# A change to a kernel

A Trainium2 kernel in Tile. Each change is traced through the code before it is run; then its result is given, and at the end why.

## The inputs

From the reference program:

~~~python
D_MODEL = 1024
BATCH = 1
SEQ = 512
DEPTH = 1
D_MIX = D_MODEL
ATTN_WIDTH = D_MIX // 2
HEAD_DIM = 64
N_HEADS = ATTN_WIDTH // HEAD_DIM
CONV_WIDTH = D_MIX - ATTN_WIDTH
CONV_GROUPS = CONV_WIDTH // HEAD_DIM
CONV_K = 31
D_IN = 3 * ATTN_WIDTH + N_HEADS + 2 * CONV_WIDTH
D_FF = int(math.ceil((8 * D_MODEL / 3) / 256) * 256)
Q_BLOCK = 128
N_MOD = 6
EPS = 1e-6
DEPTH_2 = 2
N_A_LAYERS = DEPTH_2 // 2
N_B_LAYERS = DEPTH_2 - N_A_LAYERS
M_EXPAND = 2
M_D_INNER = M_EXPAND * D_MODEL
M_HEADDIM = 64
M_HEADS = M_D_INNER // M_HEADDIM
M_GROUPS = 4
M_D_STATE = 128
M_D_CONV = 4
M_CHUNK = 128
M_CONV_DIM = M_D_INNER + 2 * M_GROUPS * M_D_STATE
M_IN_DIM = 2 * M_D_INNER + 2 * M_GROUPS * M_D_STATE + M_HEADS
SB_HEAD_DIM = 64
SB_HEADS = D_MODEL // SB_HEAD_DIM
SB_WIDTH = SB_HEADS * SB_HEAD_DIM
SB_BLOCK = 128
_drawn_inputs = setup_inputs
def setup_inputs(seed=0):
    out = dict(first_inputs(seed))
    for name, value in second_inputs(seed + 1).items():
        if name != "x":
            out[name + "_2"] = value
    return out
def setup_inputs(seed=0):
    import zlib
    import numpy as np
    out = dict(_drawn_inputs(seed))
    spreads = {}
    factors = {'conv_b': 8.0,
     'conv_ln_g': 3.706,
     'conv_ln_b': 8.0,
     'mix_pre_g': 2.847,
     'mix_post_g': 3.576,
     'ffn_pre_g': 2.721,
     'ffn_post_g': 4.053,
     'ada_b': 3.491,
     'ada_b_2': 4.789,
     'norm_g_2': 2.669,
     'm_conv_b_2': 8.0,
     'm_d_2': 11.914,
     'm_norm_g_2': 4.145,
     'kv_ada_b_2': 8.0,
     'kv_norm_g_2': 8.0}
    for name, (base, spread) in spreads.items():
        noise = np.random.default_rng([zlib.crc32(name.encode()), seed]).standard_normal(out[name].shape)
        drawn = base * np.exp(spread * noise) if base else spread * noise
        out[name] = __import__('jax').numpy.asarray(drawn.astype(out[name].dtype))
    for name, factor in factors.items():
        out[name] = (out[name] * factor).astype(out[name].dtype)
    return out
~~~

## The kernel

This version passes the check below. Parts that the changes do not touch are left out, as marked.

~~~python
from contextlib import ExitStack, nullcontext
from itertools import zip_longest
import concourse.bass as bass
import concourse.tile as tile
from concourse import mybir
from concourse._compat import with_exitstack
F32 = mybir.dt.float32
F32R = mybir.dt.float32r
I32 = mybir.dt.int32
BF16 = mybir.dt.bfloat16
AF = mybir.ActivationFunctionType
ALU = mybir.AluOpType
AX = mybir.AxisListType
P = 128
S = 512
D = 1024
NT = S // P
KD = D // P
EPS = 1e-6
NEG = -1.0e30
NRAW = 4
NRING = 4
# ... lines 23 to 32 stand in the diff
    "ffn.fin": 0, "ffn.load": 25, "ffn.osplit": -770, "ffn.split": -820, "ffn.sum": -370, "fin": 400, "fox.ba":
    220, "fox.bb": 0, "fox.bc": 410, "fox.bd": -400, "fox.be": 25, "fox.bf": 70, "fox.bl": -400, "fox.bn": 400,
    "fox.bp": 0, "fox.br": 10, "fox.colsum": 50, "fox.evac": 25, "fox.evac_t": -110, "fox.fin": 90, "fox.load":
    -200, "fox.osplit": 400, "fox.split": 0, "fox.tap": 25, "gate": -180, "keys": -860, "ln": 35, "load": 170,
    "mamba.ba": -230, "mamba.bb": -60, "mamba.bc": 40, "mamba.bd": 200, "mamba.be": 100, "mamba.bf": -400,
    "mamba.bl": -200, "mamba.bn": 0, "mamba.bp": 0, "mamba.br": 0, "mamba.colsum": 65, "mamba.evac": 160,
    "mamba.evac_t": -25, "mamba.fin": -50, "mamba.load": -360, "mamba.osplit": -100, "mamba.split": 25,
    "mamba.sum": -410, "mod": -55, "norm": 50, "off": -10, "osplit": -100, "rows": 200, "sb.evac": 400, "sb.fin":
    -90, "sb.load": 0, "sb.osplit": 50, "sb.split": -410, "sb.sum": 5, "sb_attend": -10, "scores_last": 350,
# ... lines 42 to 48 stand in the diff
            "l2 f3 p3 l3")
class Unit:
    def __init__(self, w, k0, nk, c0, nc, big=False, whole=False):
        self.src = w[k0 * P : (k0 + nk) * P, c0 : c0 + nc].rearrange("(k p) c -> p k c", p=P)
        self.nk, self.nc, self.big, self.whole = nk, nc, big, whole
        self.parts = None
# ... lines 55 to 58 left out
class Out:
    def __init__(self, b, w, ktiles, acts, big=()):
        self.b, self.acts, self.ktiles = b, acts, ktiles
        self.units = [b.add(Unit(w, k, 1, 0, D, big=i in big)) for i, k in enumerate(ktiles)]
        self.n = len(ktiles)
        self.nsplit, self.sp, self.pss, self.next = 0, {}, {}, [0] * NT
    def split(self, i):
        nc = self.b.nc
        if i // 2 not in self.sp:
            self.sp[i // 2] = self.b.big(F32R)
# ... lines 69 to 72 left out
    def steps(self, ts, ks, ahead=0):
        def step(t, hf, i):
            b = self.b
            if t not in self.pss:
                self.pss[t] = [b.psum("pa" if t < 2 else "ps") for _ in range(2)]
            while self.nsplit <= i:
                with b.prio("osplit"):
                    self.split(self.nsplit)
            wh, wl = b.take(self.units[i])
            if self.nsplit <= min(ks[-1] + ahead, self.n - 1):
                with b.prio("osplit"):
                    self.split(self.nsplit)
            sp, j = self.sp[i // 2], i % 2
            tb, cs = slice(t * P, (t + 1) * P), slice(hf * 512, hf * 512 + 512)
            b.mm3(self.pss[t][hf], sp[:, j, tb], sp[:, 2 + j, tb], wh[:, 0, cs], wl[:, 0, cs], i == 0, i == self.n - 1)
            if t == NT - 1 and hf == 1:
                b.drop(self.units[i])
        for t in ts:
            self.next[t] = ks[-1] + 1
        return [lambda t=t, hf=hf, i=i: step(t, hf, i) for t in ts for hf in (0, 1) for i in ks]
    def last(self, t):
        return self.steps([t], range(self.next[t], self.n))
    def rest(self, i0):
        steps = []
        for i in range(i0, self.n - 4, 2):
            steps += self.steps(range(NT), (i, i + 1), 2)
        return steps + self.steps((0, 1), (self.n - 4, self.n - 3), 2)
class Body:
    def __init__(self, ctx, tc, A, out):
        self.tc, self.nc, self.A, self.out = tc, tc.nc, A, out
        pool = lambda name, bufs, **kw: ctx.enter_context(tc.tile_pool(name=name, bufs=bufs, **kw))
        self.cp = pool("cp", 1)
# ... lines 105 to 107 left out
        self.bp = pool("bp", 2)
# ... lines 109 to 112 left out
        self.ps = pool("ps", 4, space=bass.MemoryType.PSUM)
        self.dram = pool("dram", 1, space=bass.MemoryType.DRAM)
# ... lines 115 to 118 left out
        self.nload = self.nsplit = self.nraw = self.ring = 0
        self.mods = {}
        self.delayed, self.late = [], []
        self.summing = False
    def instructions(self):
        return list(self.nc.cur_bb.bb.instructions)
# ... lines 125 to 130 stand in the diff
            e = str(i.engine)
            if e in prev:
                self.order(i, prev[e])
            prev[e] = i
    def behind(self, n, m):
        ins = self.instructions()
        last = {str(i.engine): i for i in ins[:m]}
        for i in ins[n:]:
            if str(i.engine) in last:
                self.order(i, last[str(i.engine)])
    def run(self, *lists):
        order = [((i + 0.5) / len(l), n, f) for n, l in enumerate(lists) for i, f in enumerate(l)]
        for _, _, f in sorted(order, key=lambda o: o[:2]):
            f()
            self.pump()
    def prio(self, name):
        n = PRIO.get(self.stage + "." + name, PRIO.get(name, 0))
        return self.tc.high_priority(n) if n else nullcontext()
    def at(self, name, steps):
        def f(step):
            with self.prio(name):
                step()
        return [lambda step=step: f(step) for step in steps]
    def urgent(self, f):
        with self.prio("chain"):
            f()
    def side(self, *lists):
        for z in zip_longest(*lists):
# ... lines 159 to 164 left out
    def psum(self, tag="ps"):
        return self.ps.tile([P, 512], F32, tag=tag, name=self.nm(tag))
    def w512(self, dt=F32):
        return self.wk.tile([P, 512], dt, tag="w512", name=self.nm("w"))
    def big(self, dt=F32):
        return self.lp.tile([P, 4, 512], dt, tag="big", name=self.nm("b"))
# ... lines 171 to 173 left out
    def add(self, u):
        self.plan.append(u)
# ... lines 176 to 180 left out
    def load(self, upto=None):
        while self.nload < (len(self.plan) if upto is None else upto) and self.nraw < NRAW:
# ... lines 183 to 185 left out
            with self.prio("load"):
                self.nc.sync.dma_start(u.raw.rearrange("p (k c) -> p k c", k=u.nk), u.src)
            u.at = self.clock
            self.nload += 1
            self.nraw += 1
    def split(self, u):
# ... lines 192 to 200 left out
        if u.big:
            b = self.big(F32R).rearrange("p a b -> p (a b)")
# ... lines 203 to 257 left out
        mm(ps, lhsT=lh, rhs=rh, start=first, stop=False)
        mm(ps, lhsT=lh, rhs=rl, start=False, stop=False)
        mm(ps, lhsT=ll, rhs=rh, start=False, stop=last)
    def proj_f(self, w, c0, ncol, act, evac):
        steps = []
        for u0 in range(0, ncol, 256):
# ... lines 264 to 266 left out
            for j0 in range(0, un, P):
                box = []
                def step(k, j0=j0, m=min(P, un - j0), kk=kk, un=un, u0=u0, units=units, box=box):
                    if k == 0:
                        box.append(self.psum("pa"))
# ... lines 272 to 277 left out
                    if k == KD - 1:
                        with self.prio("evac"):
                            evac((u0 + j0) // P, box[0])
                steps += [lambda k=k, f=step: f(k) for k in range(KD)]
        return steps
    def proj_32(self, w, c0, act, bias, evac):
# ... lines 284 to 286 left out
        def step(k0):
            if k0 == 0:
                box.append(self.psum("pa"))
# ... lines 290 to 298 left out
        def out():
            x = self.w512()
            nc.scalar.activation(x, box[0], AF.Identity, bias=bias())
            ps = self.psum()
            for c in range(NT):
                nc.tensor.transpose(ps[:, c * P : (c + 1) * P], x[:, c * P : (c + 1) * P], self.ident)
            evac(ps.rearrange("p (c k n) -> p c n k", c=NT, k=4))
        return [lambda: step(0), lambda: step(4)], out
    def proj_t(self, w, c0, act, evac, first=False):
        units = [self.add(Unit(w, k0, 2, c0, 512, big=first and k0 < 4)) for k0 in range(0, KD, 2)]
        pss = {}
        def step(t, k):
            if k == 0:
                pss[t] = self.psum("pa")
# ... lines 313 to 319 left out
            if k == KD - 1:
                if first:
                    self.late.append(lambda: evac(t, pss[t]))
                else:
                    with self.prio("evac_t"):
                        evac(t, pss[t])
# ... lines 326 to 328 left out
    def consts(self):
        nc, cp = self.nc, self.cp
        t = lambda sh, dt, n: cp.tile(sh, dt, name=n, tag=n)
        self.ident = t([P, P], F32, "ident")
        nc.gpsimd.memset(self.ident, 1.0)
        nc.gpsimd.affine_select(out=self.ident, in_=self.ident, pattern=[[-1, P]], base=0, channel_multiplier=1,
                                compare_op=ALU.is_equal, fill=0.0)
        self.identb = t([P, P], BF16, "identb")
        nc.vector.tensor_copy(self.identb, self.ident)
        self.own = t([P, S], BF16, "own")
        nc.vector.memset(self.own[:, : S - P], 0.0)
        nc.vector.tensor_copy(self.own[:, S - P :], self.ident)
# ... lines 341 to 343 left out
        nc.vector.memset(zf, 0.0)
        mf = self.w512()[:, :P]
        nc.gpsimd.affine_select(out=mf, in_=zf, pattern=[[-1, P]], base=0, channel_multiplier=1,
                                compare_op=ALU.is_ge, fill=NEG)
        self.mask_le = t([P, P], BF16, "mask_le")
        nc.vector.tensor_copy(self.mask_le, mf)
# ... lines 350 to 355 stand in the diff
        for b in (0, 32):
            nc.gpsimd.affine_select(out=e[b : b + 32, :], in_=e[b : b + 32, :], pattern=[[-1, 32]], base=0,
                                    channel_multiplier=1, compare_op=ALU.is_equal, fill=0.0)
        self.E = t([P, 32], F32R, "E")
        nc.vector.tensor_copy(self.E, e)
    def rows_to_cols(self, rows, name):
        nc = self.nc
        n = sum(r.shape[0] for r in rows)
        st = self.w512()
        o = 0
        for r in rows:
            nc.sync.dma_start(st[o : o + r.shape[0], 0:P], r)
            o += r.shape[0]
        c = self.cp.tile([P, n], F32, name=name, tag=name)
        def f(ps=None):
            ps = self.psum() if ps is None else ps
            nc.tensor.transpose(ps[:, :n], st[:n, 0:P], self.ident[:n, :n])
            nc.vector.tensor_copy(c, ps[:, :n])
        return c, f
    def bcast_row(self, row):
        t = self.bp.tile([P, D], F32, tag="bc", name=self.nm("bc"))
        self.nc.sync.dma_start(t, row.partition_broadcast(P))
        return t
    def colsum(self, out, parts):
# ... lines 380 to 383 left out
    def ada_sums(self, w, c0, c, fin):
        nc = self.nc
        box = {}
        def step(k):
            def f(raw):
                if k == 0:
                    self.summing = True
                    box["a"] = self.bp.tile([P, D], F32, tag="bc", name=self.nm("acc"))
                acc, ck = box["a"], c[:, k : k + 1]
                if k == 0:
                    nc.vector.tensor_scalar(acc, raw, ck, None, ALU.mult)
                else:
                    nc.vector.scalar_tensor_tensor(acc, raw, ck, acc, ALU.mult, ALU.add)
                if k == KD - 1:
                    self.after(16, lambda: fin(acc))
            return f
        return [Sums(w, k, c0, step(k)) for k in range(KD)]
    def ada_cols(self, w, c0, c, bias, gain, name):
        nc = self.nc
        def fin(acc):
            ps = self.psum()
            with self.prio("colsum"):
                for j in range(KD):
                    self.colsum(ps[:, j : j + 1], [acc[:, j * P : (j + 1) * P]])
            g = self.cp.tile([P, KD], F32, name=name, tag=name)
            b = self.v[bias]
# ... lines 410 to 416 left out
        return self.ada_sums(w, c0, c, fin)
    def ada_row(self, w, c0, brow, grow, c, name):
        nc = self.nc
        def fin(acc):
# ... lines 421 to 425 left out
            def bias():
                for hf in range(2):
                    hs = slice(hf * 512, hf * 512 + 512)
                    nc.vector.tensor_tensor(acc[0:1, hs], acc[0:1, hs], b[hf][0:1, :], ALU.add)
            def row():
                ps, s = self.psum()[:, :256], self.w512()[:, :256]
                with self.prio("colsum"):
                    for j in range(4):
                        nc.tensor.matmul(ps[32 * j : 32 * j + 32, :], lhsT=self.ones[:, 0:32],
                                         rhs=acc[:, j * 256 : j * 256 + 256], start=True, stop=True)
# ... lines 436 to 450 left out
        self.nc.scalar.activation(junk, src, AF.Square, scale=scale, accum_out=dst)
# ... lines 452 to 462 left out
    def rsqrt(self, m, new):
        nc = self.nc
        i, y, u, mh = new(), new(), new(), new()
        steps = [
# ... lines 467 to 477 left out
        ps = self.psum()
# ... lines 479 to 525 left out
        def f():
            G, Sh = (self.mods[n] for n in mod)
            y = [v.rearrange("p (k c) -> p k c", k=4) for v in xn]
            for k in range(4):
                for i in range(2):
                    g, s = G[:, 4 * i + k : 4 * i + k + 1], Sh[:, 4 * i + k : 4 * i + k + 1]
                    if i == 0:
                        nc.vector.tensor_scalar(y[i][:, k, :], pt[i][:, k, :], g, s, ALU.mult, ALU.add)
                    else:
                        nc.scalar.activation(y[i][:, k, :], pt[i][:, k, :], AF.Identity, scale=g, bias=s)
                if k == 3:
                    for i in range(2):
                        hi, lo = h()[0][i][:, :, tb], h()[1][i][:, :, tb]
                        nc.scalar.copy(hi, y[i])
                        nc.gpsimd.tensor_tensor(lo, y[i], hi.bitcast(F32), ALU.subtract)
            if keep is not None:
                for i in range(2):
                    (nc.scalar.copy, nc.vector.tensor_copy)[i](keep()[i][:, :, tb], pt[i])
# ... lines 544 to 570 left out
        nc.scalar.activation(e, e, AF.Exp, scale=-1.0)
# ... lines 572 to 581 left out
    def stack(self, hi, lo, src, r, scale=None):
# ... lines 583 to 598 left out
    def qk(self, ps, qs, ks, kx, t, mask, extra=None):
# ... lines 600 to 611 left out
    def pv(self, Ps, v, c0, done, tag="pa"):
        nc = self.nc
        box, pts = {}, {}
        def trans(s, e):
            if s == 0 and e == 0:
                box["po"] = self.psum(tag)
            N = S - s * P
            ps = self.psum()
            for t in range(s, NT):
                nc.tensor.transpose(ps[:, (t - s) * P : (t - s + 1) * P], Ps()[e][t][:, s * P : (s + 1) * P], self.ident)
            pts[s, e] = self.w512()
            (nc.scalar.copy, nc.vector.tensor_copy)[e](pts[s, e][:, :N], ps[:, :N])
        def mms(s):
            for e in (0, 1):
                c = c0 + 64 * e
                nc.tensor.matmul(box["po"][64 * e : 64 * e + 64, s * P :], lhsT=v[:, s, c : c + 64],
                                 rhs=pts[s, e][:, : S - s * P], start=s == 0, stop=s == NT - 1)
        steps = []
        for i in range(8 + LAG):
            def f(i=i):
                if i < 8:
                    trans(i // 2, i % 2)
                if i >= LAG and (i - LAG) % 2:
                    mms((i - LAG) // 2)
            steps.append(f)
        return steps + [lambda: done(box["po"])]
    def fox(self):
        nc, A = self.nc, self.A
        w = A["w_in"][0]
        act = lambda: self.h
        h = self.h = self.new_h()
        got = {}
        keep = lambda n: lambda j, ps: got.__setitem__(n, ps)
        cu = []
        for k in range(KD):
            cu.append(self.add(Unit(w, k, 1, 1544 + P, 7 * P)))
        c3 = self.proj_f(w, 1544, P, act, keep("val"))
        self.sums = (self.ada_cols(A["ada_w"][0], 4 * D, self.c1, "bG2", "gG2", "G2")
                     + self.ada_cols(A["ada_w"][0], 3 * D, self.c1, "bS2", None, "S2")
                     + self.ada_row(A["ada_w"][0], 2 * D, A["ada_b"][:, 2 * D : 3 * D], A["mix_post_g"], self.c1, "g1"))
        v = []
        pv = self.proj_t(w, 1024, act, lambda t, ps: nc.scalar.copy(v[0][:, t, :], ps))
        lf = []
        def ef(ps):
# ... lines 656 to 660 left out
            lf.append(f)
        pf, f1 = self.proj_32(w, 1536, act, lambda: self.b_f, ef)
        X, Y, Q = [], [], []
        for i in range(4):
            def eq(j, ps):
                X.append(self.big(F32R))
                if not Y:
                    Y.append(self.big(F32R))
# ... lines 669 to 672 left out
                    self.stack_k(X[-1][:, 2 + e, :], Y[0][:, 2 * (i % 2) + e, :], ps, e)
            self.rate = RATE[i]
            Q.append((self.proj_f(w, i * P, P, act, eq), self.proj_f(w, 512 + i * P, P, act, ek)))
        self.rate = 1
        y, at = [], []
        out = Out(self, A["w_o"][0], list(range(8)),
# ... lines 679 to 722 stand in the diff
            if k == 1:
                self.ada_raw(KD - 1)
            hk, lk = h[0][k // 4][:, k % 4, :], h[1][k // 4][:, k % 4, :]
            prods = [(j, a, b) for a, b in ((wh, hk), (wl, hk), (wh, lk)) for j in (0, 4, 1, 5, 2, 6, 3)]
            if k + 2 < KD:
                self.first_sums(k + 2, 0)
            for i, (j, a, b) in enumerate(prods):
# ... lines 730 to 736 left out
                nc.tensor.matmul(acc[j], lhsT=a[:, 0, j * P : j * P + P], rhs=b, start=k == 0 and i < 7,
                                 stop=k == KD - 1 and i >= 14)
                if k == KD - 1 and i >= 14 and j in (3, 4, 5, 6):
                    sg = sigmoid(acc[j])
                    if j > 3:
                        tp.append(conv(j - 3, acc[j - 4], sg))
            if k == KD - 2:
# ... lines 744 to 761 stand in the diff
        def f2():
            ps = self.psum()
            for c in range(NT):
                for b in range(c + 1):
                    nc.tensor.matmul(ps[:8, c * P : (c + 1) * P], lhsT=lf[0][:, 8 * b : 8 * b + 8],
                                     rhs=self.U if b == c else self.ones, start=b == 0, stop=b == c)
            nc.scalar.mul(hl[0:8, :], ps[:8, :], -1.0)
            nc.vector.scalar_tensor_tensor(hl[32:40, :], ps[:8, :], -1.0, hl[0:8, :].bitcast(F32),
# ... lines 770 to 778 stand in the diff
            pr[i] = Ps, rs, ri = self.probs(), self.small(8), self.small(8)
            def step(t, e):
                N = (t + 1) * P
                hh = 2 * i + e
                ps = self.psum()
                self.qk(ps, X[i][:, e, :], X[i][:, 2 + e, :], Y[0][:, 2 * (i % 2) + e, :], t, self.mask_le,
                        (self.E[:, hh : hh + 1].to_broadcast([P, P]), hl))
                nm = self.small()
                nc.vector.reduce_max(nm, ps[:, :N], AX.X, negate=True)
                nc.scalar.activation(Ps[e][t], ps[:, :N], AF.Exp, bias=nm,
                                     accum_out=rs[:, 2 * t + e : 2 * t + e + 1])
                if t == NT - 1 and e == 1:
                    nc.vector.reciprocal(ri, rs)
            return [lambda t=t, e=e: step(t, e) for t in range(NT) for e in (0, 1)]
        def attend(i, tag="pa"):
            def done(ps):
                row = self.psum()
                for t in range(NT):
                    for e in (0, 1):
                        nc.tensor.matmul(row[64 * e : 64 * e + 64, t * P : (t + 1) * P], rhs=self.ident,
                                         lhsT=pr[i][2][:, 2 * t + e : 2 * t + e + 1].to_broadcast([P, 64]),
                                         start=True, stop=True)
                R = self.w512()
                nc.scalar.copy(R, row)
                nc.vector.tensor_tensor(at[0][:, i, :], ps, R, ALU.mult)
            return self.pv(lambda: pr[i][0], v[0], i * P, done, tag)
        main = [q for i in range(1, 4) for q in Q[i]]
        box = {}
        def mean():
            s = [self.w512(), self.w512()]
            nc.gpsimd.tensor_tensor(s[0], yc[:, 0, :], yc[:, 1, :], ALU.add)
            nc.vector.tensor_tensor(s[1], yc[:, 2, :], yc[:, 3, :], ALU.add)
            nc.gpsimd.tensor_tensor(s[0], s[0], s[1], ALU.add)
            mu = self.psum()
            nc.tensor.matmul(mu, lhsT=self.ones, rhs=s[0], start=True, stop=True)
            for ct in range(4):
                nc.vector.scalar_tensor_tensor(yc[:, ct, :], mu, -1.0 / 512.0, yc[:, ct, :], ALU.mult, ALU.add)
        def square(ct):
            sq = box["sq", ct] = self.w512()
            nc.scalar.activation(sq, yc[:, ct, :], AF.Square)
            if ct % 2:
                nc.gpsimd.tensor_tensor(sq, box["sq", ct - 1], sq, ALU.add)
            if ct == 3:
                nc.gpsimd.tensor_tensor(sq, box["sq", 1], sq, ALU.add)
        def factor():
            ps, m = self.psum(), self.small(4)
            with self.prio("colsum"):
                for t in range(NT):
                    self.colsum(ps[:, t : t + 1], [box["sq", 3][:, t * P : (t + 1) * P]])
            nc.vector.tensor_scalar(m, ps[:, 0:NT], 1.0 / 512.0, EPS, ALU.mult, ALU.add)
            r, steps = self.rsqrt(m, lambda: self.small(4))
            self.side(steps)
            box["r"] = self.w512()
            nc.scalar.copy(box["r"], self.as_row(r))
        def scale(ct):
            (nc.vector, nc.gpsimd)[ct % 2].tensor_tensor(yc[:, ct, :], yc[:, ct, :], box["r"], ALU.mult)
            nc.scalar.activation(yc[:, ct, :], yc[:, ct, :], AF.Silu, scale=self.v_ln_g[:, ct : ct + 1],
                                 bias=self.v_ln_b[:, ct : ct + 1])
        ln = [mean] + [lambda ct=ct: square(ct) for ct in range(4)] + [factor]
# ... lines 838 to 851 stand in the diff
    def ffn(self):
        nc, A = self.nc, self.A
        w = A["w_ffn_in"][0]
        a2, kw = A["ada_w_2"], A["kv_ada_w_2"]
        F = 2816
        g, gt, box = [], {}, {}
# ... lines 858 to 861 left out
        def eut(t, ps):
            nc.vector.tensor_tensor(gt[t], ps, gt[t], ALU.mult)
            pt = self.psum()
            for j in range(4):
                nc.tensor.transpose(pt[:, j * P : (j + 1) * P], gt[t][:, j * P : (j + 1) * P], self.ident)
            nc.scalar.copy(g[0][:, :, t * P : (t + 1) * P], pt.rearrange("p (j c) -> p j c", j=4))
        self.first["ffn"] = self.proj_t(w, 0, act, egt, first=True)
        self.sums = (self.ada_row(A["ada_w"][0], 5 * D, A["ada_b"][:, 5 * D : 6 * D], A["ffn_post_g"], self.c1, "g2")
# ... lines 870 to 874 left out
        main = []
        for u0 in range(512, F, 256):
# ... lines 877 to 880 left out
            def eu(j, ps, gs=gs, u0=u0):
                i = u0 // P + j
                if i // 4 == len(g):
                    g.append(self.big())
                nc.vector.tensor_tensor(g[i // 4][:, i % 4, :], ps, gs[j], ALU.mult)
            main += self.proj_f(w, u0, 256, act, eg) + self.proj_f(w, F + u0, 256, act, eu)
        out = Out(self, A["w_ffn_out"][0], list(range(F // P)), lambda k: g[k // 4][:, k % 4, :])
# ... lines 888 to 890 left out
        g.append(self.big())
        self.run(ut)
        self.run(main)
# ... lines 894 to 896 left out
    def mamba(self):
        nc, A = self.nc, self.A
        cp = self.cp
        T = lambda sh, n, dt=F32: cp.tile(sh, dt, tag=n, name=n)
        w = A["m_in_w_2"][0]
        act = lambda: self.h
        got, z, xsT, BC, yT = {}, {}, {}, [], []
        mw, mb = lambda: self.m_conv_w, lambda: self.v_mconv_b
        def ez(g):
            def f(t, ps):
                if t == 0:
                    z[g] = self.big()
                nc.scalar.activation(z[g][:, t, :], ps, AF.Silu)
            return f
        def conv(idx, dst):
            def f(j, ps):
                i = idx + j
                cv = self.w512()
                nc.scalar.activation(cv, ps, AF.Identity, scale=mw()[:, 72 + i : 73 + i], bias=mb()[:, i : i + 1])
                for d in (1, 2, 3):
                    m = (3 - d) * 24 + i
                    nc.vector.scalar_tensor_tensor(cv[:, d:], ps[:, : S - d], mw()[:, m : m + 1], cv[:, d:],
                                                   ALU.mult, ALU.add)
                nc.scalar.activation(dst(j), cv, AF.Silu)
            return f
        def dst(g):
            def f(j):
                if j == 0:
                    xsT[g] = self.big()
                return xsT[g][:, j, :]
            return f
        def pxbc(g):
            return (self.proj_f(w, 4096 + g * P, P, act, conv(16 + g, lambda j: BC[0][:, 2 * (g % 2), :]))
                    + self.proj_f(w, 4608 + g * P, P, act, conv(20 + g, lambda j: BC[0][:, 2 * (g % 2) + 1, :]))
                    + self.proj_f(w, 2048 + g * 512, 512, act, conv(4 * g, dst(g))))
        self.first["mamba"] = self.proj_t(w, 0, act, ez(0), first=True)
        QT = []
# ... lines 934 to 946 left out
        main = [pxbc(0)]
# ... lines 948 to 989 left out
        def ssd(g):
# ... lines 991 to 995 left out
            def scores():
                ps = self.psum()
                for cs in cs_:
                    nc.tensor.matmul(ps[:, cs], lhsT=B()[:, cs], rhs=C()[:, cs], start=True, stop=True)
                box["sc"] = self.w512()
                nc.scalar.copy(box["sc"], ps)
# ... lines 1002 to 1004 left out
            def bt():
# ... lines 1006 to 1014 left out
            def rows(i):
                box["M", i] = self.big()
                nc.sync.dma_start(box["M", i].rearrange("p a b -> p (a b)"),
                                  cumd[0:1, (2 * g + i) * 4 * S : (2 * g + i + 1) * 4 * S].partition_broadcast(P))
            def decay(i):
# ... lines 1020 to 1022 left out
                nc.gpsimd.affine_select(out=m4, in_=m4, pattern=[[0, NT], [1, P]], base=0, channel_multiplier=-1,
                                        compare_op=ALU.is_ge, fill=-NEG)
                for c, cs in enumerate(cs_):
                    nc.scalar.activation(m[:, cs], m[:, cs], AF.Exp, scale=-1.0,
                                         bias=QT[0][:, 1, 32 * c + hh : 32 * c + hh + 1])
# ... lines 1028 to 1119 left out
    def sb(self):
        nc, A = self.nc, self.A
# ... lines 1122 to 1125 left out
            def f(t, ps):
                if t == 0:
                    vs.append(self.big())
                nc.scalar.copy(vs[hf][:, t, :], ps)
# ... lines 1130 to 1138 left out
        Q = []
# ... lines 1140 to 1168 left out
        def scores(i):
            Ps = pr[i] = self.probs()
            def step(t, e):
                N = (t + 1) * P
                ps = self.psum()
                self.qk(ps, X[i][:, e, :], X[i][:, 2 + e, :], Y[0][:, 2 * (i % 2) + e, :], t, None)
                pr_, R = Ps[e][t], self.w512()
                nc.scalar.activation(R[:, :N], ps[:, :N], AF.Sigmoid, scale=-1.0)
                nc.scalar.activation(pr_, ps[:, :N], AF.Sigmoid)
                nc.vector.tensor_tensor_scan(R[:, 0:N][:, ::-1], R[:, 0:N][:, ::-1], self.own[:, S - N : S][:, ::-1], 0.0,
                                             ALU.mult, ALU.max)
                nc.gpsimd.tensor_tensor(pr_[:, : N - 1], pr_[:, : N - 1], R[:, 1:N], ALU.mult)
                nc.gpsimd.memset(pr_[:, N - 1 : N], 0.0)
            return [lambda t=t, e=e: step(t, e) for t in range(NT) for e in (0, 1)]
        def attend(i, tag="pa"):
            def done(ps):
                if i % 4 == 0:
                    ots.append(self.big())
                nc.vector.tensor_tensor(ots[i // 4][:, i % 4, :], ps, zt[i], ALU.mult)
            return self.pv(lambda: pr[i], vs[i // 4], i % 4 * P, done, tag)
        def keys(i):
            def step(e):
                if e == 0:
                    X.append(self.big(F32R))
                    if not Y:
                        Y.append(self.big(F32R))
                self.stack_k(X[i][:, 2 + e, :], Y[0][:, 2 * (i % 2) + e, :], ks[i // 4][:, i % 4, :], e)
            return [lambda: step(0), lambda: step(1)]
        self.run(Q[0][0] + Q[0][1], keys(0))
        for i in range(7):
            self.run(Q[i + 1][0], self.at("sb_attend", attend(i - 1)) if i else [], self.at("keys", keys(i + 1)))
            self.run(Q[i + 1][1], self.at("sb_scores", scores(i)))
        self.run(out.steps((0, 1), (0, 1)), self.at("attend_last", attend(6)))
        self.run(out.steps((0, 1), (2, 3)), self.at("scores_last", scores(7)))
        self.run(out.steps((0, 1), (4, 5)), self.at("attend_last", attend(7, "ps")))
        gate = self.mods["gs"]
        fg = self.bcast_row(A["final_g_2"].unsqueeze(0))
        nc.scalar.activation(self.small(), self.ones[:, 0:1], AF.Sqrt, scale=0.0)
        def end(t):
# ... lines 1208 to 1216 left out
            nc.scalar.mul(o[0], o[0], r)
# ... lines 1218 to 1220 left out
        self.run(out.steps((0,), (6, 7)))
        end(0)
        self.run(out.steps((1,), (6, 7)))
        end(1)
        self.run(out.steps((2,), range(8)))
        end(2)
        self.run(out.steps((3,), range(8)))
        end(3)
    def startup(self):
        nc, A, cp = self.nc, self.A, self.cp
        rows = lambda ap: ap.rearrange("a (n p) -> (a n) p", p=P)
        aw, ab = A["ada_w"][0], A["ada_b"]
        st = self.w512()
        nc.sync.dma_start(st[0:8, 0:P], rows(A["c"]))
        nc.scalar.dma_start(st[8:24, 0:P], rows(ab[:, 0 : 2 * D]))
        sg = self.w512()
        nc.scalar.dma_start(sg[0:8, 0:P], rows(A["mix_pre_g"]))
        for t in range(NT):
            nc.sync.dma_start(self.x[:, t, :], A["x"][0, t * P : (t + 1) * P, :])
        self.consts()
        def warm(i):
            if WARM[i]:
                ps = self.psum()
            for _ in range(WARM[i]):
                nc.tensor.matmul(ps, lhsT=self.own[:, 0:P], rhs=self.own, start=True, stop=True)
        def ada_raw(k):
            v = raws[k] = self.big().rearrange("p a (k c) -> p (a k) c", c=256)
            for b in (0, 1):
                nc.sync.dma_start(v[:, :, b * P : (b + 1) * P],
                                  aw[:, b * D + k * P : b * D + k * P + P].rearrange("(k p) c -> p k c", p=P))
        raws, accs = {}, {}
        for k in range(KD - 1):
# ... lines 1253 to 1260 stand in the diff
        nc.scalar.activation(self.c1, ps[:, 0:8], AF.Silu)
        nc.scalar.activation(self.small(), self.ones[:, 0:1], AF.Sqrt, scale=0.0)
        v0 = cp.tile([P, 24], F32, name="v0", tag="v0")
        nc.vector.tensor_copy(v0[:, 0:8], ps[:, 8:16])
        nc.vector.tensor_scalar(v0[:, 8:16], ps[:, 16:24], 1.0, None, ALU.add)
        warm(7)
        xT = [self.big(), self.big()]
        ss = [self.small(4), self.small(4)]
        for t in range(NT):
            if t == 1:
                ps = self.psum()
                nc.tensor.transpose(ps[:, 0:8], sg[:8, 0:P], self.ident[:8, :8])
# ... lines 1273 to 1278 left out
            for i in range(2):
                ps = self.psum("pa" if t % 2 else "ps")
                for k in range(4):
                    nc.tensor.transpose(ps[:, k * P : (k + 1) * P],
                                        self.x[:, t, i * 512 + k * P : i * 512 + (k + 1) * P], self.ident)
# ... lines 1284 to 1286 left out
        sums = self.psum("pa")
# ... lines 1288 to 1302 left out
        def first_sums(k, part):
            raw = raws[k]
            if part == 0:
                accs[k] = acc, p, p2 = [self.w512()[:, :256] for _ in range(3)]
                for i, a in enumerate((p, p2)):
                    nc.scalar.mul(a, raw[:, i, :], self.c1[:, i : i + 1])
                nc.gpsimd.tensor_tensor(p, p, p2, ALU.add)
                nc.vector.tensor_scalar(acc, raw[:, 2, :], self.c1[:, 2:3], None, ALU.mult)
            acc, p, _ = accs[k]
            for kk in ((3, 4), (5, 6, 7))[part]:
                nc.vector.scalar_tensor_tensor(acc, raw[:, kk, :], self.c1[:, kk : kk + 1], acc, ALU.mult, ALU.add)
            if part == 1:
                nc.vector.tensor_tensor(acc, acc, p, ALU.add)
        def first_ones(k):
            for b in (0, 1):
                self.colsum(sums[:, 2 * k + b : 2 * k + b + 1], [accs[k][0][:, b * P : (b + 1) * P]])
# ... lines 1319 to 1322 left out
        def first_cols(k, between=None):
# ... lines 1324 to 1329 left out
            nc.scalar.activation(hi, v, AF.Identity, scale=g, bias=s)
            if between:
                between()
            nc.scalar.activation(y, v, AF.Identity, scale=g, bias=s)
# ... lines 1334 to 1346 left out
        nc.vector.reciprocal(q, q)
        nc.vector.tensor_tensor(u, q, q, ALU.mult)
        nc.vector.tensor_tensor(u, u, mh, ALU.mult)
        nc.vector.scalar_tensor_tensor(r, u, 1.5, q, ALU.subtract, ALU.mult, reverse0=True)
        return r
    def vectors(self):
# ... lines 1353 to 1366 stand in the diff
            nc.gpsimd.memset(v, 0.0)
            nc.sync.dma_start(v[0:n, :], A[b].rearrange("a n -> n a"))
        nc.sync.dma_start(self.Db, A["m_d_2"][0:1, :].partition_broadcast(P))
        def step():
            for f in (f0, f1, f2):
                f()
            nc.scalar.activation(self.c2, cr[:, 32:40], AF.Silu)
        return step
    def build(self):
        cp = self.cp
        self.x = cp.tile([P, NT, D], F32, name="x", tag="x")
        self.c1 = cp.tile([P, KD], F32, name="c1", tag="c1")
        self.c2 = cp.tile([P, KD], F32, name="c2", tag="c2")
# ... lines 1380 to 1388 left out
_INS = [
    "x", "c", "w_in", "b_f", "conv_w", "conv_b", "conv_ln_g", "conv_ln_b", "w_o", "w_ffn_in", "w_ffn_out",
    "mix_pre_g", "mix_post_g", "ffn_pre_g", "ffn_post_g", "ada_w", "ada_b", "c_2", "ada_w_2", "ada_b_2", "norm_g_2",
    "m_in_w_2", "m_conv_w_2", "m_conv_b_2", "m_dt_bias_2", "m_a_log_2", "m_d_2", "m_norm_g_2", "m_out_w_2",
    "kv_ada_w_2", "kv_ada_b_2", "kv_norm_g_2", "kv_w_2", "sb_in_w_2", "sb_out_w_2", "final_g_2",
]
_OUT = (1, S, D)
# ... lines 1396 to 1410 left out
~~~

## The check

Each version is built for the chip and then run in the instruction-level simulator with its race detector on. The run must end, and the outputs must be finite and agree with the reference within bounds. A version can fail by a data race, a semaphore race, a deadlock, NaN or inf, wrong values, a read of memory that it has not written, or a refusal by the build. The simulator fills memory that was never written with NaN and refuses most reads of bytes that still belong to an earlier tile. Tile gives a tile its slot at its first write; tiles of one tag take their slots in the order in which the code first writes them, while other ready work may be reordered; a deadlock over slots is found when the kernel is built.

## Change 1, to the kernel above

~~~diff
--- before.py
+++ after.py
@@ -23,10 +23,9 @@
 DMA_STEPS = (5, 12)
 LAG = 4
 LO = {"conv": (1, 3), "fox": (1, 2), "ffn": (0, 1), "mamba": (0, 1), "sb": (0, 1), "start": (2, 3)}
-NTAP = (30, 30, 0, 0)
 PRIO = {
     "attend": 15, "attend_last": 190, "ba": 100, "bb": -800, "bc": 200, "bd": 100, "be": 25, "bf": -770, "bl":
-    -400, "bn": 90, "bp": -200, "br": -5, "bt": -50, "chain": 100, "colsum": 50, "conv.evac": 20, "conv.fin": 200,
+    -400, "bn": 90, "bp": -200, "br": -5, "bt": -50, "chain": 100, "colsum": 50, "conv_mm": 3000, "conv.evac": 20, "conv.fin": 200,
     "conv.split": 0, "conv.sum": -100, "conv.tap": -800, "decay": -860, "erows": 190, "evac": -390, "evac_t": 430,
     "factor": 400, "ffn.ba": 40, "ffn.bb": -400, "ffn.bc": 200, "ffn.bd": -25, "ffn.be": 0, "ffn.bf": -25,
     "ffn.bl": 210, "ffn.bn": 100, "ffn.bp": -20, "ffn.br": 0, "ffn.colsum": 0, "ffn.evac": 400, "ffn.evac_t": -25,
@@ -42,7 +41,6 @@
     "split": -25, "state": 420, "sum": -70, "trans": -15, "xs": -15
 }
 RATE = (1, 2, 2, 4)
-TAPS = (4, 9, 11, 4, 5, 4, 1, 2, 8, 3, 8, 13, 0, 5, 7, 7, 8, 18, 11, 0, 6, 0, 0, 0, 0, 0)
 WARM = (5, 1, 1, 1, 4, 0, 6, 5)
 AHEAD = 11
 BOUNDARY = ("m0 a0 b0 m1 m2 a1 c0 n0 e0 c1 a2 r0 n1 f0 e1 r1 m3 c2 a3 n2 p0 e2 f1 c3 n3 e3 r2 l0 f2 p1 l1 r3 p2 "
@@ -125,6 +123,9 @@
     def order(self, i, prev):
         self.tc.add_manual_dep(i, prev.name, mybir.DependencyInfo(
             mybir.DependencyClass.NoSync, mybir.DependencyReason.DATA), reason="order")
+    def wait(self, i, prev):
+        self.tc.add_manual_dep(i, prev.name, mybir.DependencyInfo(
+            mybir.DependencyClass.Sync, mybir.DependencyReason.DATA), reason="wait")
     def in_order(self):
         prev = {}
         for i in self.instructions():
@@ -350,6 +351,11 @@
         self.U = t([P, P], F32, "U")
         nc.gpsimd.affine_select(out=self.U, in_=self.ones, pattern=[[1, P]], base=0, channel_multiplier=-1,
                                 compare_op=ALU.is_ge, fill=0.0)
+        self.E4 = t([P, 32], F32, "E4")
+        nc.gpsimd.memset(self.E4, 1.0)
+        for b in range(0, P, 32):
+            nc.gpsimd.affine_select(out=self.E4[b : b + 32, :], in_=self.E4[b : b + 32, :], pattern=[[-1, 32]], base=0,
+                                    channel_multiplier=1, compare_op=ALU.is_equal, fill=0.0)
         e = self.w512()[:, :32]
         nc.gpsimd.memset(e, 0.0)
         nc.gpsimd.memset(e[:64, :], 1.0)
@@ -679,44 +685,49 @@
                   lambda k: at[0][:, k, :] if k < 4 else y[0][:, k - 4, :], big=range(4))
         assert not self.sums
         yield
-        taps, ptaps = [], []
         def sigmoid(gate):
             sg = self.w512()
             nc.scalar.activation(sg, gate, AF.Sigmoid)
             return sg
+        ud = [self.dram.tile([P, S + 4], F32, name=f"u{ct}", tag=f"u{ct}") for ct in range(4)]
+        taps = []
         def conv(ct, val, sg):
-            u = us[:, ct, :]
+            u = self.w512()
             nc.vector.tensor_tensor(u, val, sg, ALU.mult)
-            def tap(d):
-                wc = self.conv_w[:, (30 - d) * 4 + ct : (30 - d) * 4 + ct + 1]
-                acc = yc[:, ct, d:]
-                def f():
-                    with self.prio("tap"):
-                        g()
-                def g():
-                    if d == 0:
-                        nc.scalar.activation(acc, u, AF.Identity, scale=wc, bias=self.v_conv_b[:, ct : ct + 1])
-                    elif d <= NTAP[ct - 1]:
-                        nc.vector.scalar_tensor_tensor(acc, u[:, : S - d], wc, acc, ALU.mult, ALU.add)
-                    else:
-                        p = self.w512()[:, : S - d]
-                        nc.scalar.mul(p, u[:, : S - d], wc)
-                        nc.gpsimd.tensor_tensor(acc, acc, p, ALU.add)
-                return f
-            tap(0)()
-            return [tap(d) for d in range(1, 31)]
-        def some(l, n):
-            r, l[:n] = l[:n], []
-            return r
+            nc.sync.dma_start(ud[ct][:, 4:], u)
+            u4 = self.big()
+            loads = [nc.sync.dma_start(u4[32 * s : 32 * s + 32, :, :],
+                                       ud[ct][:, 1 + s : 1 + s + S].rearrange("(g c) x -> c g x", g=4))
+                     for s in range(4)]
+            def products():
+                ps = self.psum()
+                with self.prio("conv_mm"):
+                    for m in range(8):
+                        for g in range(4):
+                            i = nc.tensor.matmul(ps[32 * g : 32 * g + 32, 4 * m :], lhsT=taps[ct // 2][:, ct % 2, 7 - m, g, :],
+                                                 rhs=u4[:, g, : S - 4 * m], start=m == 0, stop=m == 7)
+                            if m == g == 0:
+                                for l in loads:
+                                    self.wait(i.ins, l.ins)
+                nc.scalar.activation(yc[:, ct, :], ps, AF.Identity, bias=self.v_conv_b[:, ct : ct + 1])
+            return products
+        def diagonals():
+            w4 = self.conv_w.rearrange("p (m t g) -> p m t g", m=8, t=4)
+            for i in range(2):
+                taps.append(self.big().rearrange("p a b -> p (a b)").rearrange("p (t m g c) -> p t m g c", t=2, m=8, g=4))
+                for t in range(2):
+                    nc.gpsimd.tensor_tensor(taps[i][:, t], w4[:, :, 2 * i + t, :].unsqueeze(3).to_broadcast([P, 8, 4, 32]),
+                                            self.E4.unsqueeze(1).unsqueeze(1).to_broadcast([P, 8, 4, 32]), ALU.mult)
         self.stage = "start"
         self.startup()
+        self.u_pads = [u[:, 0:4] for u in ud]
         acc = [self.psum("pa" if j < 3 else "ps") for j in range(7)]
         tp = []
         for k in range(KD):
             wh, wl = self.take(cu[k])
             self.drop(cu[k])
             if k == KD - 1:
-                yc, us = self.big(), self.big()
+                yc = self.big()
                 y.append(yc)
             self.advance()
             self.load()
@@ -744,18 +755,17 @@
                 self.conv_step(self.first_psum[:, P:])
         self.in_order()
         n = len(self.instructions())
-        taps += [t for z in zip(*tp[:2]) for t in z]
-        ptaps += tp[2]
         self.stage = "conv"
+        diagonals()
         vectors = self.vectors()
-        self.run(c3, some(taps, TAPS[0]), some(ptaps, TAPS[1]))
+        self.run(c3)
         self.behind(n, m)
         vectors()
-        tp = conv(0, got["val"], sg)
-        ptaps[:] = [t for z in zip_longest(ptaps, tp) for t in z if t]
+        tp.append(conv(0, got["val"], sg))
         self.stage = "fox"
         v.append(self.big())
-        self.run(pv, some(taps, TAPS[2]), some(ptaps, TAPS[3]))
+        self.run(pv[:8])
+        self.run(pv[8:], tp[:3])
         self.run(pf)
         hl = self.w512(F32R)
         nc.gpsimd.memset(hl.bitcast(F32), 0.0)
@@ -770,9 +780,9 @@
                                            ALU.mult, ALU.subtract)
         self.run(Q[0][0][:4])
         self.urgent(f1)
-        self.run(Q[0][0][4:] + Q[0][1][:4], some(taps, TAPS[4]), some(ptaps, TAPS[5]))
+        self.run(Q[0][0][4:] + Q[0][1][:4], tp[3:])
         self.urgent(f2)
-        self.run(Q[0][1][4:], some(taps, TAPS[6]), some(ptaps, TAPS[7]))
+        self.run(Q[0][1][4:])
         at.append(self.big())
         pr = {}
         def scores(i):
@@ -838,14 +848,12 @@
         ln += [lambda ct=ct: scale(ct) for ct in range(4)]
         idle = [lambda: None]
         for i in range(3):
-            n = TAPS[8 + 4 * i :]
-            self.run(main[2 * i], self.at("attend", attend(i - 1)) if i else [], some(taps, n[0]), some(ptaps, n[1]))
-            self.run(main[2 * i + 1], self.at("scores", scores(i)) + idle, some(taps, n[2]), some(ptaps, n[3]))
-        self.run(out.steps((0, 1), (0, 1)), self.at("attend_last", attend(2, "ps")), some(taps, TAPS[20]),
-                 some(ptaps, TAPS[21]))
-        self.run(out.steps((0, 1), (2,)), self.at("scores_last", scores(3)) + idle, taps, ptaps)
-        self.run(self.at("attend_last", attend(3, "ps")), self.at("ln", ln[:6]))
-        self.run(out.steps((0, 1), (3,)) + out.steps((2, 3), range(4)), self.at("ln", ln[6:]))
+            self.run(main[2 * i], self.at("attend", attend(i - 1)) if i else [], self.at("ln", ln[:1] if i else []))
+            self.run(main[2 * i + 1], self.at("scores", scores(i)) + idle, self.at("ln", ln[1:6] if i == 1 else ln[6:] if i else []))
+        self.run(out.steps((0, 1), (0, 1)), self.at("attend_last", attend(2, "ps")))
+        self.run(out.steps((0, 1), (2,)), self.at("scores_last", scores(3)) + idle)
+        self.run(self.at("attend_last", attend(3, "ps")))
+        self.run(out.steps((0, 1), (3,)) + out.steps((2, 3), range(4)))
         self.run(out.steps((0, 1), (4, 5)))
         self.h = self.new_h()
         self.boundary(out, lambda: self.mods["g1"], True, ("G2", "S2"), act, self.first["ffn"])
@@ -1253,8 +1261,17 @@
             ada_raw(k)
             if k < NRAW:
                 self.load(k + 1)
-        cw, self.conv_step = self.rows_to_cols([A["conv_w"][0].rearrange("t (n p) -> (t n) p", p=P), rows(A["conv_b"])], "cw")
-        self.conv_w, self.v_conv_b = cw[:, 0:124], cw[:, 124:128]
+        sw = self.w512()[:, :P]
+        nc.gpsimd.memset(sw[0:16, 0:32], 0.0)
+        for i in range(8):
+            s0 = int(i == 0)
+            nc.sync.dma_start(sw[16 * i : 16 * i + 16, 32 * s0 :].rearrange("g (s c) -> g s c", c=32),
+                              A["conv_w"][0][4 * i + s0 - 1 : 4 * i + 3, :].rearrange("s (g c) -> g s c", c=32))
+        self.conv_w = cp.tile([P, P], F32, name="cw", tag="cw")
+        def conv_step(ps):
+            nc.tensor.transpose(ps[:, :P], sw, self.ident)
+            nc.vector.tensor_copy(self.conv_w, ps[:, :P])
+        self.conv_step = conv_step
         warm(0)
         ps = self.psum()
         nc.tensor.transpose(ps[:, :24], st[:24, 0:P], self.ident[:24, :24])
@@ -1353,14 +1370,19 @@
         nc, A, cp = self.nc, self.A, self.cp
         rows = lambda ap: ap.rearrange("a (n p) -> (a n) p", p=P)
         ab, b2, kb = A["ada_b"], A["ada_b_2"], A["kv_ada_b_2"].unsqueeze(0)
-        cr, f0 = self.rows_to_cols([rows(A["conv_ln_g"]), rows(A["conv_ln_b"]), rows(A["m_conv_b_2"]), rows(A["c_2"])], "vec")
+        cr, f0 = self.rows_to_cols([rows(A["conv_ln_g"]), rows(A["conv_ln_b"]), rows(A["m_conv_b_2"]), rows(A["c_2"]),
+                                    rows(A["conv_b"])], "vec")
         self.m_conv_w, f1 = self.rows_to_cols([A["m_conv_w_2"][0].rearrange("t (n p) -> (t n) p", p=P)], "m_conv_w")
         bg, f2 = self.rows_to_cols([rows(ab[:, 3 * D : 5 * D]), rows(A["ffn_pre_g"]), rows(b2[0:1, 0 : 2 * D]),
                                     rows(A["norm_g_2"]), rows(b2[1:2, 0 : 2 * D]), rows(kb),
                                     rows(A["kv_norm_g_2"].unsqueeze(0))], "bg")
         for i, n in enumerate(("bS2", "bG2", "gG2", "bSm", "bGm", "gGm", "gGs", "bSs", "bGs", "bSk", "bGk", "gGk")):
             self.v[n] = bg[:, 8 * i : 8 * i + 8]
-        self.v_ln_g, self.v_ln_b, self.v_mconv_b = cr[:, 0:4], cr[:, 4:8], cr[:, 8:32]
+        self.v_ln_g, self.v_ln_b, self.v_mconv_b, self.v_conv_b = cr[:, 0:4], cr[:, 4:8], cr[:, 8:32], cr[:, 40:44]
+        z = self.w512()[:, 0:4]
+        nc.gpsimd.memset(z, 0.0)
+        for u in self.u_pads:
+            nc.sync.dma_start(u, z)
         self.b_f, self.dt_bias, self.Db = (cp.tile([P, n], F32, name=s, tag=s)
                                            for n, s in ((1, "b_f"), (1, "dt_bias"), (32, "Db")))
         for v, n, b in ((self.b_f, 8, "b_f"), (self.dt_bias, 32, "m_dt_bias_2")):
~~~

### Trace

1. Hunks in order.
   - `NTAP` and `TAPS` go; `PRIO` gains `conv_mm`.
   - `wait` adds a Sync manual dependency.
   - `E4`, [128,32] fp32 in `cp`, is built.
   - `conv` now writes `u` to a DRAM tile `ud[ct]` of [128,516], loads four shifted copies into a `big` tile `u4`, and returns `products`, which does 32 matmuls into one `ps` bank.
   - `diagonals` fills two `big` tiles in `taps`; `us` is removed.
   - `self.u_pads` names columns 0:4 of each `ud`.
   - The `run` calls drop the tap lists and take `tp`; the layer norm moves earlier.
   - `startup` loads the conv weights in a new layout through `sw` and a [128,128] `cw`.
   - `vectors` takes `conv_b` into `cr` and writes zeros to the pads.

2. Weight layout: does `conv_w` hold the taps `products` expects?
   - For i=0, `s0`=1: rows 0:3 go to `sw[0:16, 32:128]`, and the memset covers `sw[0:16, 0:32]`.
   - For i=1: rows 3:7 go to partitions 16..31, all 128 columns. For i=7: rows 27:31 go to partitions 112..127.
   - So all of `sw` is written. After the transpose, `conv_w[32s+c, 16i+4t+g]` = w[4i+s-1, channel 128t+32g+c].
   - The view `"p (m t g) -> p m t g"` with m=8, t=4 reads exactly that. The layout is right.

3. Convolution index.
   - `u4[32s+c, g, x]` = `ud[32g+c, 1+s+x]`, and u begins at column 4, so it holds u[x+s-3].
   - Output column 4m+x takes `taps` index 7-m, which is w[4(7-m)+s-1] = w[27-4m+s]. The delay is 4m+3-s and the old code used w[30-d] = w[27-4m+s]. They agree.
   - m=0: 512 columns. m=3: rhs width 500, output 12:512. m=7: width 484, output 28:512. Sizes match.
   - The arithmetic is right provided columns 1..3 of `ud` are zero: s=0, x=0..2 reads columns 1, 2, 3; s=1 reads 2, 3; s=2 reads 3.

4. PSUM accumulation. Each g has its own quadrant `ps[32*g : 32*g+32]`. With m outer, `start=m == 0` comes once in each quadrant and covers all 512 columns. The Trainium skill's PSUM page states that a first matmul clears the bank over the quadrants it writes and that groups in different quadrants are independent. Nothing breaks here.

5. `diagonals`: a `big` tile has 2048 fp32 elements per partition, and 2·8·4·32 = 2048. The GpSimd operands are all SBUF: weights stepping 16, 1, 0 and `E4` stepping 0, 0, 1. Three free dimensions with matching shapes. `conv_w` is copied from PSUM in `conv_step`, called at k == KD-2, before `diagonals()`. `E4` is written in `consts`, and its four slices start on 0, 32, 64, 96. All closed.

6. Bias: `cr` rows are 4+4+24+8 = 40, then `conv_b` at 40:44. `self.v_conv_b` is bound in `vectors`, and `f0` runs in `vectors()` before `self.run(pv[8:], tp[:3])`, the first `products`. The old immediate read of the bias in `tap(0)()` is gone. Good.

7. Who writes the pads, and when, relative to the loads?
   - The only write in the printed lines is in `vectors`: `for u in self.u_pads: nc.sync.dma_start(u, z)`. It stands in the body of the method, so it is emitted at `vectors = self.vectors()`, which comes after the k loop, `self.in_order()` and `diagonals()`.
   - The reads stand in `conv`: `ud[ct][:, 1 + s : 1 + s + S]`, emitted when `conv` is called, not inside `products`.
   - At k=7, i>=14, the j order is 0, 4, 1, 5, 2, 6, 3. For j=4, `tp.append(conv(j - 3, acc[j - 4], sg))` runs `conv(1, ...)`; j=5 gives ct=2, j=6 gives ct=3. All twelve loads of ct 1..3 are emitted inside the loop.
   - For these tiles the code order is: write columns 4:516, read columns 1..515 in four loads, then write columns 0:4.

8. Can scheduling put the pad write first? Dependencies come from code order, so a read followed by a write of the same bytes makes the pad write wait for the load. The manual edges point from matmuls to `loads` and say nothing about the pads. `self.behind(n, m)` only places new instructions later. So the loads of s=0, 1, 2 for ct 1, 2, 3 read columns 1..3 before anything wrote them. For ct=0, `conv(0, got["val"], sg)` comes after `vectors`, so its pads are zero.

9. Consequence. The simulator fills never-written bytes with NaN. If the read is let through, `u4[0:32, :, 0:3]`, `u4[32:64, :, 0:2]` and `u4[64:96, :, 0:1]` take them. The first product over them feeds columns 4m..4m+2 for every m, since NaN times the zeros of the diagonal is still NaN, so channels spread across the whole group of 32. That would reach `yc`, then the layer norm. The first wrong event is the read itself.

10. Remaining places, briefly.
    - `sg` of gate 0 is the last sigmoid (j=3), still used by `conv(0, ...)`; the `wk` size is left out.
    - `big` adds four `u4` and two `taps` and drops `us`; the `lp` size is also left out, so slots cannot be totalled. The `u4` tiles are released by `products` in the first fox runs, before most of X is made.
    - `ln[:1]` first runs at i=1, after `tp[3:]` wrote `yc[:, 0, :]`. `ln[6:]` at i=2 precedes `out.steps((0, 1), (4, 5))`. Order kept.
    - `z` is memset before its DMAs.

11. Weighing. The index algebra, PSUM groups, bias and norm order hold. One fault is on every schedule: the pad columns of `ud[1]`, `ud[2]`, `ud[3]` are loaded before the zeros are stored. It should surface as a read of DRAM never written, with NaN spreading from it if the read is let through. A slot deadlock at build is possible but not shown. Forecast: failure by the unwritten read, with NaN as the close alternative name.

Verdict before the run: it reads memory that it has not written, or goes out of bounds (chance of passing: 6 in 100).

### Result

The version produced NaN or inf.

~~~text
NonfiniteError: u1_95 has 384 nan elements, 0.5859375%
~~~

## Why change 1 failed

Another version passed the same check. Against the failing version:

~~~diff
--- before.py
+++ after.py
@@ -719,8 +719,8 @@
                     nc.gpsimd.tensor_tensor(taps[i][:, t], w4[:, :, 2 * i + t, :].unsqueeze(3).to_broadcast([P, 8, 4, 32]),
                                             self.E4.unsqueeze(1).unsqueeze(1).to_broadcast([P, 8, 4, 32]), ALU.mult)
         self.stage = "start"
+        self.u_pads = [u[:, 0:4] for u in ud]
         self.startup()
-        self.u_pads = [u[:, 0:4] for u in ud]
         acc = [self.psum("pa" if j < 3 else "ps") for j in range(7)]
         tp = []
         for k in range(KD):
@@ -1261,15 +1261,18 @@
             ada_raw(k)
             if k < NRAW:
                 self.load(k + 1)
-        sw = self.w512()[:, :P]
+        sw = self.w512()[:, : P + 4]
         nc.gpsimd.memset(sw[0:16, 0:32], 0.0)
+        nc.gpsimd.memset(sw[:, P:], 0.0)
         for i in range(8):
             s0 = int(i == 0)
-            nc.sync.dma_start(sw[16 * i : 16 * i + 16, 32 * s0 :].rearrange("g (s c) -> g s c", c=32),
+            nc.sync.dma_start(sw[16 * i : 16 * i + 16, 32 * s0 : P].rearrange("g (s c) -> g s c", c=32),
                               A["conv_w"][0][4 * i + s0 - 1 : 4 * i + 3, :].rearrange("s (g c) -> g s c", c=32))
+        for u in self.u_pads:
+            nc.sync.dma_start(u, sw[:, P:])
         self.conv_w = cp.tile([P, P], F32, name="cw", tag="cw")
         def conv_step(ps):
-            nc.tensor.transpose(ps[:, :P], sw, self.ident)
+            nc.tensor.transpose(ps[:, :P], sw[:, :P], self.ident)
             nc.vector.tensor_copy(self.conv_w, ps[:, :P])
         self.conv_step = conv_step
         warm(0)
@@ -1379,10 +1382,6 @@
         for i, n in enumerate(("bS2", "bG2", "gG2", "bSm", "bGm", "gGm", "gGs", "bSs", "bGs", "bSk", "bGk", "gGk")):
             self.v[n] = bg[:, 8 * i : 8 * i + 8]
         self.v_ln_g, self.v_ln_b, self.v_mconv_b, self.v_conv_b = cr[:, 0:4], cr[:, 4:8], cr[:, 8:32], cr[:, 40:44]
-        z = self.w512()[:, 0:4]
-        nc.gpsimd.memset(z, 0.0)
-        for u in self.u_pads:
-            nc.sync.dma_start(u, z)
         self.b_f, self.dt_bias, self.Db = (cp.tile([P, n], F32, name=s, tag=s)
                                            for n, s in ((1, "b_f"), (1, "dt_bias"), (32, "Db")))
         for v, n, b in ((self.b_f, 8, "b_f"), (self.dt_bias, 32, "m_dt_bias_2")):
~~~

The message names `u1`, the DRAM tile of `ct` 1, and counts 384 NaN elements at 0.5859375%. That is 384 of 65,536 = 128 × 512, the size of one load `ud[ct][:, 1 + s : 1 + s + S]`; 384 is 128 rows × 3 columns. Only the `s` = 0 load covers three pad columns: 1, 2 and 3.

`conv(1, ...)` is called in the k loop at j = 4, before any other `conv`, and issues its store and loads there. The store `ud[ct][:, 4:]` leaves columns 0 to 3 unwritten. The zeros come only from `vectors`, called after the loop, and Tile tracks dependencies from the traced order, so that write waits behind the loads. The simulator fills never-written memory with NaN.

The repair moves `self.u_pads = ...` before `self.startup()`, zeroes `sw[:, P:]`, and stores it to every pad inside `startup`, ahead of all `conv` calls. The loads then depend on that store, so this cures the fault. The `z` store is dropped.

A chip could be harmed too (not run): by the code, the loads deliver whatever bytes the DRAM held, and the products add them, weighted by taps, into early output columns in place of zeros.

The trace in hindsight. The forecast of a failure was right, and so was its cause; the verdict named it a read of unwritten memory, where the result is NaN or inf. The cause is the one that steps 7 and 8 found: pads stored in `vectors`, after the loop's loads. Step 3 fixed the columns, and its `s` = 0 case reads columns 1, 2, 3, which times 128 rows gives the message's 384. Step 11 expected "a read of DRAM never written", with NaN as the close alternative; the check reported that same read as NaN in `u1`. Step 10 left the `wk` and `lp` slot counts open because the lines were left out; this run, and the repaired version that passes with the same `big` tiles, settle the doubt about a deadlock at build.

To carry over. When a change pads a DRAM buffer and loads it at shifted offsets, check that the pad store is traced before the first load for each buffer. A store traced later waits for the loads and cannot feed them.
